# A change to a kernel

A Trainium2 kernel in raw Bass. Each change is traced through the code before it is run; then its result is given, and at the end why.

## The inputs

From the reference program:

~~~python
D_MODEL = 1024
BATCH = 1
SEQ = 256
DEPTH = 2
DEC_BATCH = 8
DEC_SEQ = 1
PAST_LEN = 1024
PAGE_SIZE = 128
N_META = 16
N_EVEN = (DEPTH + 1) // 2
N_ODD = DEPTH // 2
CHUNK = 128
RET_HEADS = 4
RET_DK = 64
RET_DV = 128
S5_WIDTH = 512
S5_GROUP = 16
S5_GROUPS = S5_WIDTH // S5_GROUP
S5_STATE = 64
RWKV_HEAD = 64
RWKV_WIDTH = 512
RWKV_HEADS = RWKV_WIDTH // RWKV_HEAD
LORA_W = 64
LORA_A = 64
LORA_G = 128
RWKV_PROJ = 3 * RWKV_WIDTH + LORA_W + LORA_A + LORA_G
RWKV_GN_EPS = 64e-5
MLA_HEADS = 8
Q_LORA = 384
KV_LORA = 256
QK_NOPE = 64
QK_ROPE = 32
V_HEAD = 64
MLA_WIDTH = MLA_HEADS * V_HEAD
MLA_SCALE = (QK_NOPE + QK_ROPE) ** -0.5
ROPE_THETA = 10000.0
N_EGROUPS = 4
E_PER_GROUP = 4
N_EXPERTS = N_EGROUPS * E_PER_GROUP
FINE_TOPK = 2
D_EXPERT = 256
DN_ALPHA = (2 * DEPTH) ** 0.25
DN_BETA = (8 * DEPTH) ** -0.25
EVEN_IN = 2 * RET_HEADS * RET_DK + 2 * RET_HEADS * RET_DV + S5_WIDTH
EVEN_OUT = RET_HEADS * RET_DV + S5_WIDTH
ODD_OUT = RWKV_WIDTH + MLA_WIDTH
~~~

The reference program's inputs, by name, type and shape:

~~~text
x_prompt: float32 [1, 256, 1024]
x_sample: float32 [8, 1, 1024]
state_ret: float32 [1, 8, 4, 64, 128]
state_s5_re: float32 [1, 8, 32, 64]
state_s5_im: float32 [1, 8, 32, 64]
state_wkv: float32 [1, 8, 8, 64, 64]
state_shift: float32 [1, 8, 1792]
cache_kv: float32 [80, 1, 128, 256]
cache_krope: float32 [80, 1, 128, 32]
page_table: int32 [8, 8]
meta_tokens: float32 [16, 1024]
ev_w_in: float32 [1, 1024, 2048]
ret_gn_g: float32 [1, 512]
ret_gn_b: float32 [1, 512]
s5_a_re: float32 [1, 32, 64]
s5_a_im: float32 [1, 32, 64]
s5_log_dt: float32 [1, 32]
s5_b_re: float32 [1, 32, 64, 16]
s5_b_im: float32 [1, 32, 64, 16]
s5_c_re: float32 [1, 32, 16, 64]
s5_c_im: float32 [1, 32, 16, 64]
s5_d: float32 [1, 512]
s5_w_glu: float32 [1, 512, 512]
s5_b_glu: float32 [1, 512]
ev_w_out: float32 [1, 1024, 1024]
od_w_in: float32 [1, 1024, 2464]
rwkv_mu: float32 [1, 1792]
rwkv_w0: float32 [1, 512]
rwkv_w2: float32 [1, 64, 512]
rwkv_a0: float32 [1, 512]
rwkv_a2: float32 [1, 64, 512]
rwkv_g2: float32 [1, 128, 512]
rwkv_k_k: float32 [1, 512]
rwkv_k_a: float32 [1, 512]
rwkv_r_k: float32 [1, 8, 64]
rwkv_gn_g: float32 [1, 512]
rwkv_gn_b: float32 [1, 512]
mla_q_norm: float32 [1, 384]
mla_w_qb: float32 [1, 384, 768]
mla_kv_norm: float32 [1, 256]
mla_w_uk: float32 [1, 256, 8, 64]
mla_w_uv: float32 [1, 256, 8, 64]
od_w_out: float32 [1, 1024, 1024]
ln1_g: float32 [2, 1024]
ln1_b: float32 [2, 1024]
ln2_g: float32 [2, 1024]
ln2_b: float32 [2, 1024]
moe_w_coarse: float32 [2, 1024, 4]
moe_b_coarse: float32 [2, 4]
moe_w_fine: float32 [2, 4, 1024, 4]
moe_b_fine: float32 [2, 4, 4]
moe_w_gate: float32 [2, 16, 1024, 256]
moe_w_up: float32 [2, 16, 1024, 256]
moe_w_down: float32 [2, 16, 256, 1024]
~~~

## The kernel

This version passes the check below. Parts that the changes do not touch are left out, as marked.

~~~python
import math
from contextlib import ExitStack
import numpy as np
import concourse.bass as bass
from concourse import mybir
F32 = mybir.dt.float32
I32 = mybir.dt.int32
ALU = mybir.AluOpType
ACT = mybir.ActivationFunctionType
AX = mybir.AxisListType
P = 128
D = 1024
# ... lines 13 to 15 left out
NT = NPR + NB
# ... lines 17 to 21 left out
RH, RDK, RDV = 4, 64, 128
SG_N, SC_N, SP_N = 32, 16, 64
GP = SG_N // 2
CL = 8
# ... lines 26 to 29 left out
WH, WD = 8, 64
# ... lines 31 to 35 left out
MH, NOPE, ROPE, VH = 8, 64, 32, 64
QL, KVL = 384, 256
# ... lines 38 to 131 left out
class Steps:
    def __init__(self, eng, own):
        self.eng, self.own, self.n = eng, own, {}
    def mark(self, ins, sem):
        ins.then_inc(sem, 1)
        self.n[sem.name] = self.n.get(sem.name, 0) + 1
    def do(self, ins, sem=None):
        sem = self.own if sem is None else sem
        self.mark(ins, sem)
        self.eng.wait_ge(sem, self.n[sem.name])
# ... lines 142 to 147 left out
def program(nc, a, outs):
    sems = {}
    with ExitStack() as ctx:
        def sb(name, shape, dt=F32):
            return ctx.enter_context(nc.sbuf_tensor(name, shape, dt))
        def sem(name):
            return ctx.enter_context(nc.semaphore(name))
        def ev(name):
            if name not in sems:
                sems[name] = sem(name)
            return sems[name]
# ... lines 159 to 168 left out
        v_full, v_free, a_full, a_free = sem("v_full"), sem("v_free"), sem("a_full"), sem("a_free")
        w_in = [sem(f"w_in{i}") for i in range(NSLOT)]
        dve_step, act_step, pool_step = sem("dve_step"), sem("act_step"), sem("pool_step")
        def dram(name, shape):
            return nc.dram_tensor(name, shape, F32, kind="Internal").ap()
        u_dram, y_dram = dram("u_tok_dram", [NT, 512]), dram("y_tok_dram", [NT, 512])
        srow_dram = dram("srow_dram", [NB, 1024])
        def cst(name):
            o, w = COFF[name]
            return CST[:, o:o + w]
# ... lines 179 to 181 left out
        def part(o, *dims):
            n = int(np.prod(dims))
            assert o + n <= SCRATCH, (o, dims)
            v = S[:, o:o + n]
            if len(dims) == 1:
                return v
            names = "abcd"[:len(dims)]
            return v.rearrange("p (" + " ".join(names) + ") -> p " + " ".join(names), **dict(zip(names[1:], dims[1:])))
# ... lines 190 to 196 left out
        eps = {1e-5: cst("eps")[:, 0:1], 64e-5: cst("eps")[:, 1:2], 1e-6: cst("eps")[:, 2:3]}
        QK, GATE, VF, UF = (part(o, 4, NT) for o in (M_QK, M_GATE, M_VF, M_UF))
# ... lines 199 to 226 left out
        OT, OSQ, OSD = part(M_R3, 4, NT), part(M_R3 + 1120, 4, NT), part(M_R3 + 2240, 4, NT)
# ... lines 228 to 265 left out
        s5_loads = [
            (A_RE, a["s5_a_re"][0].rearrange("(g two) s -> g (two s)", two=2)),
            (A_IM, a["s5_a_im"][0].rearrange("(g two) s -> g (two s)", two=2)),
            (LDT, a["s5_log_dt"].rearrange("l (g two) -> (l g) two", two=2)),
        ]
        for j, n in enumerate(("s5_b_re", "s5_b_im")):
            s5_loads.append((BRAW[:, j], a[n][0].rearrange("(g two) s c -> (two s) g c", two=2)))
        for j, n in enumerate(("s5_c_re", "s5_c_im")):
            for t in range(2):
                for two in range(2):
                    s5_loads.append((CN[:, j, t, two * SP_N:(two + 1) * SP_N],
                                     a[n][0].rearrange("(t g two) c s -> t two g c s", t=2, two=2)[t, two]))
        router_loads = []
        for l in range(2):
# ... lines 280 to 282 left out
            router_loads.append((RB[:, l, 0:4], a["moe_b_coarse"][l:l + 1, :].to_broadcast([P, 4])))
            router_loads.append((RB[:, l, 4:20], a["moe_b_fine"][l:l + 1].rearrange("l g e -> l (g e)").to_broadcast([P, 16])))
# ... lines 285 to 310 left out
            fills[S_ODO + j] = [(SLOT_view(SLOT, S_ODO + j, KD, 256), a["od_w_out"][0].rearrange("(k p) c -> p k c", p=P)[:, :, 256 * j:256 * j + 256])]
        def landed(n):
            return sum(16 * len(fills[m]) for m in range(n % NSLOT, n + 1, NSLOT))
# ... lines 314 to 319 stand in the diff
        XR, XK, XV = XM[:, 0:4], XM[:, 4:8], XM[:, 8:12]
        DIF = part(9520, RT_N, NT)
        SW, AS, KK = (part(9520 + 1120 * i, 4, NT) for i in range(3))
        TW, GX = part(12880, NT), part(13160, NT)
        GG, K2, CS, RTF, ATF, KTF, BTF, KLF, BLF, BON = (part(13440 + 1120 * i, 4, NT) for i in range(10))
        YW = CS
        E1, E2, E3 = (part(1120 * i, 4, NT) for i in range(3))
# ... lines 327 to 331 left out
        WKS = resv(0, 32, WD)
        SV5, SVV = part(30272, 5, WD), part(30592, 32)
        SAS, SYS = part(30624, 32), part(30656, 32)
        NTM, TM_, TTM, XX = (part(25664 + 1024 * i, 2, 4, P) for i in range(4))
        ST = part(29760, 2, 4, WD)
        AKT, RBT, RKT = (part(1024 * i, 2, 4, P) for i in range(3))
# ... lines 338 to 347 stand in the diff
        KRR, RT1, RT2 = part(6160, NT), part(6440, NT), part(6720, NT)
        Q96, K96 = part(18432, MH, NT), part(20672, MH, NT)
# ... lines 350 to 371 left out
        def odd_pe(pe, V, A, close, until, slot, used, to_fm, project, fm_sums, out_and_moe):
# ... lines 373 to 407 left out
            pe.wait_ge(ev("wkv_in"), 1)
            n_st = 0
            for tt, (c0, r) in enumerate(PT):
# ... lines 411 to 424 left out
                for par in range(2):
                    pe.wait_ge(ev("t_init"), 2 * tt + par + 1)
# ... lines 427 to 459 left out
                for h in range(WH):
                    ins = pe.matmul(heads(b, r)[64 * (h % 2):64 * (h % 2) + 64, h // 2, :], TA[:r, WD * h:WD * h + WD], RBT[:r, h % 2, h // 2, 0:r], start=True, stop=True)
# ... lines 462 to 465 left out
                for c in range(nch):
                    b = V.claim()
                    k = slice(WC * c, WC * c + rc)
                    for h in range(WH):
                        o, hs = slice(64 * (h % 2), 64 * (h % 2) + 64), slice(WD * h, WD * h + WD)
                        pe.matmul(b[o, WD * (h // 2):WD * (h // 2) + WD], TA[k, hs], BLK[k, hs], start=True, stop=True)
                        q = b[o, 256 + WD * (h // 2):256 + WD * (h // 2) + WD]
                        pe.matmul(q, BLK[k, hs], TV[k, hs], start=True, stop=False)
                        ins = pe.matmul(q, KLK[k, hs], VTK[k, hs], start=False, stop=True)
# ... lines 475 to 477 left out
                for h in range(WH):
                    o, hs = slice(64 * (h % 2), 64 * (h % 2) + 64), slice(WD * h, WD * h + WD)
                    q = heads(by, r)[o, h // 2, :]
                    pe.matmul(q, TV[:r, hs], RBT[:r, h % 2, h // 2, 0:r], start=(h < 2), stop=False, skip_group_check=True)
                    pe.matmul(q, VTK[:r, hs], RKT[:r, h % 2, h // 2, 0:r], start=False, stop=True, skip_group_check=True)
                until("gc")
                for c in range(nch):
# ... lines 485 to 489 left out
                    for h in range(WH):
                        o = slice(64 * (h % 2), 64 * (h % 2) + 64)
                        ins = pe.matmul(b[o, WD * (h // 2):WD * (h // 2) + WD], GTM[o, c, h // 2, :], ST[o, n_st % 2, h // 2, :], start=True, stop=True)
                    close(V, ins, "state")
                    for h in range(WH):
                        o = slice(64 * (h % 2), 64 * (h % 2) + 64)
# ... lines 496 to 501 left out
            for hp in range(4):
                ins = pe.transpose(b[0:WD, P * hp:P * hp + P], ST[:, n_st % 2, hp, :], ident)
# ... lines 504 to 506 left out
            for m in range(4):
                ins = pe.transpose(b[:, NB * m:NB * m + NB], YR8[0:NB, P * m:P * m + P], ident[:NB, :NB])
            close(V, ins, "yw_smp")
# ... lines 510 to 517 stand in the diff
            ukv = S_UKV
            uk, uv = SLOT_view(SLOT, ukv, 2, 512), SLOT_view(SLOT, ukv, 2, 512, 1024)
            slot(S_QB)
# ... lines 521 to 529 left out
            for h in range(MH):
# ... lines 531 to 538 left out
            for h in range(MH):
                until(f"q{h}")
                b = V.claim()
                close(V, pe.matmul(b[0:96, 0:NT], cst("perm32")[0:96, 0:96], Q96[0:96, h, :], start=True, stop=True), f"qr{h}")
            pe.wait_ge(ev("cnf_ready"), 1)
            for h in range(MH):
# ... lines 545 to 631 left out
            for q in range(NB // 2):
                b = V.claim()
                for sm in (2 * q, 2 * q + 1):
                    o, f = b[0:MH, KVL * (sm % 2):KVL * (sm % 2) + KVL], slice(MH * sm, MH * sm + MH)
# ... lines 636 to 641 left out
            for k in range(2):
                for sm in range(NB):
                    ins = pe.transpose(b[:, 64 * k + MH * sm:64 * k + MH * sm + MH], O8[0:MH, sm, P * k:P * k + P], ident[:MH, :MH])
# ... lines 645 to 647 left out
            for h in range(MH):
                o = slice(64 * (h % 2), 64 * (h % 2) + 64)
                for k in range(2):
                    ins = pe.matmul(b[o, NB * (h // 2):NB * (h // 2) + NB], uv[:, k, VH * h:VH * h + VH], OLT[:, k, h:64:MH], start=(k == 0), stop=(k == 1))
            close(V, ins, "yd_smp")
            used(ukv, V)
            until(f"yd{MH - 1}")
            out_and_moe(1, S_ODO)
            pe.wait_ge(ev("ln_done"), 4)
            for t, (c0, r) in enumerate(TT):
                for h in range(2):
                    b = V.claim()
# ... lines 660 to 666 stand in the diff
                b = V.take()
                s.do(dve.tensor_copy(SHO[0:NB + 1, P * q:P * q + P * n], b[0:NB + 1, 0:P * n]), v_free)
            s.mark(sub(DIF[:, :, 1:NPR], PR[:, :, 0:NPR - 1], PR[:, :, 1:NPR]), dve_step)
            s.mark(dve.tensor_scalar(DIF[:, :, 0], PR[:, :, 0], -1.0, None, ALU.mult), dve_step)
            b = V.take()
            s.do(sub(DIF[:, :, NPR:NT], b[:, 0:RT_N * NB].rearrange("p (m b) -> p m b", m=RT_N), PR[:, :, NPR:NT]), v_free)
            dve.wait_ge(dve_step, s.n["dve_step"])
            s.do(mul(DIF, DIF, bc(vec("rwkv_mu", 0, RT_N), [P, RT_N, NT], 2)))
            s.do(add(XM, DIF, PR), ev("xm_ready"))
            v4 = lambda name, w=NT: bc(vec(name, 0, 4), [P, 4, w], 2)
            until("as")
            s.do(mul(KK, XK, v4("rwkv_k_k")))
            s.do(mul(E1, KK, KK), ev("kk_sq_in"))
            s.do(dve.tensor_scalar(E3, AS, -1.0, None, ALU.add))
            s.do(mul(E3, E3, v4("rwkv_k_a")))
            s.do(dve.scalar_tensor_tensor(K2, E3, 1.0, XK, ALU.add, ALU.mult))
            for m in range(4):
                ins = dve.tensor_tensor_scan(CS[:, m, 0:NPR], cst("scan"), SW[:, m, 0:NPR], 0.0, ALU.mult, ALU.add)
                s.do(ins, ev("cs_ready") if m == 3 else None)
            s.do(sub(ATF[:, :, 0:NPR], CS[:, :, 0:NPR], SW[:, :, 0:NPR]))
            nf = NPR // WC
            chunks = lambda v: v[:, :, 0:nf * WC].rearrange("p m (c l) -> p m c l", l=WC)
            s.do(sub(chunks(KLF), chunks(CS), chunks(CS)[:, :, :, WC - 1:WC].to_broadcast([P, 4, nf, WC])))
            s.do(sub(KLF[:, :, nf * WC:NPR], CS[:, :, nf * WC:NPR], CS[:, :, NPR - 1:NPR].to_broadcast([P, 4, NPR - nf * WC])), ev("exp_in"))
            until("kk_sq")
            s.do(dve.tensor_scalar(E2, E2, 1e-12, None, ALU.max))
            s.do(dve.reciprocal(E2, E2))
            s.do(mul(KK, KK, E2))
            s.do(mul(E1, XR, v4("rwkv_r_k")))
            s.do(mul(E1, E1, K2), ev("bonus_in"))
            s.do(mul(BTF, KK, AS))
            cols = slice(NPR, NT)
            s.mark(dve.tensor_scalar(SMP[:, 0], KK[:, :, cols], -1.0, None, ALU.mult), dve_step)
# ... lines 700 to 704 left out
            for m in range(4):
                b = V.take()
                s.do(mul(BON[:, m, :], b[:, 0:NT], XV[:, m, :]), v_free)
            pc_ = slice(0, NPR)
            s.do(mul(RTF[:, :, pc_], RTF[:, :, pc_], XR[:, :, pc_]))
            s.do(dve.scalar_tensor_tensor(ATF[:, :, pc_], ATF[:, :, pc_], -1.0, KK[:, :, pc_], ALU.mult, ALU.mult))
# ... lines 711 to 713 left out
            s.do(mul(KTF[:, :, pc_], K2[:, :, pc_], KTF[:, :, pc_]), ev("wkv_in"))
            dve.wait_ge(ev("stores"), 16 * 8)
# ... lines 716 to 720 left out
            for tt, (c0, r) in enumerate(PT):
                for dst in (ATK, BLK, KLK, VTK):
                    empty(dst[:r, :], 512, r)
                def heads(b, n):
                    return b[:n, 0:4 * n].rearrange("p (h x) -> p h x", h=4)
                def mk(name):
                    return bc(cst(name)[:r, 0:r], [r, 4, r], 1)
                for par in range(2):
# ... lines 729 to 733 left out
                    for dst, name in ((AKT, "strictT"), (RBT, "inclT"), (RKT, "inclT")):
                        b = V.take()
                        s.do(mul(m_(dst), heads(b, r), mk(name)), v_free)
# ... lines 737 to 755 left out
                for c in range(nch):
                    s.do(mul(GTM[:, c], bc(cst("id64"), [P, 4, WD], 1), bc(PL[:, :, 4 * tt + c], [P, 4, WD], 2)))
                    b = V.take()
                    s.do(dve.tensor_copy(CCM[:, c], b[:, 256:512].rearrange("p (h x) -> p h x", h=4)))
                    s.do(add(GTM[:, c], GTM[:, c], b[:, 0:256].rearrange("p (h x) -> p h x", h=4)), v_free)
                for c in range(nch):
                    b = V.take()
# ... lines 763 to 789 stand in the diff
            for m in range(3):
                s.do(dve.scalar_tensor_tensor(QAN[:, m, :], QA[:, m, :], vec("mla_q_norm", m), MSD[:, 0], ALU.mult, ALU.mult), ev("qan_ready") if m == 2 else None)
            until("kv_var")
# ... lines 793 to 798 stand in the diff
            s.do(add(KRR, RT1, RT2), ev("krr_ready"))
            for q in range(4):
                b = V.take()
                s.do(dve.tensor_copy(WUKT[0:64, 2 * q:2 * q + 2, :], b[0:64, :].rearrange("p (h c) -> p h c", h=2)), v_free)
            ro = slice(64, 96)
            for h in range(MH):
                b = V.take()
                s.do(mul(RT2[ro], b[ro, 0:NT], cst("sinr")[ro]))
                s.do(mul(RT1[ro], Q96[ro, h, :], cst("cosr")[ro]))
                s.do(add(Q96[ro, h, :], RT1[ro], RT2[ro]), v_free)
            s.do(dve.tensor_copy(K96[ro], bc(KRR[ro], [32, MH, NT], 1)), ev("k96_rope"))
            for t, (c0, r) in enumerate(TT):
                empty(VM[:r, t, :], 512, r)
            for t, (c0, r) in enumerate(TT):
                empty(CT9[:r, t, :], 288, r)
            dve.wait_ge(ev("stores"), 16 * 10)
            empty(CS8[0:NB, :], 288, NB)
            b = V.take()
            s.do(dve.tensor_copy(C8T[0:96], b[0:96, 0:3 * NB].rearrange("p (k b) -> p k b", k=3)), v_free)
            b = V.take()
            s.do(dve.memset(QLP[0:96], 0.0))
            s.do(dve.tensor_copy(QLF[0:96, 0:2, :], b[0:96, 0:128].rearrange("p (k f) -> p k f", k=2)))
# ... lines 821 to 824 left out
            def take_scores(h):
                for t, (c0, r) in enumerate(PT):
                    b = V.take()
                    if c0:
                        s.do(dve.tensor_scalar(SCM[:r, h % 2, t, 0:c0], b[:r, 0:c0], SCALE, None, ALU.mult))
                    s.do(dve.scalar_tensor_tensor(SCM[:r, h % 2, t, c0:c0 + r], b[:r, c0:c0 + r], SCALE, cst("causal")[:r, 0:r], ALU.mult, ALU.add), v_free)
# ... lines 831 to 844 stand in the diff
                for half in range(2):
                    b = V.take()
                    o = SCS[0:64, 512 * half:512 * half + 512]
                    s.do(dve.tensor_copy(o, b[0:64, :]) if h == 0 else add(o, o, b[0:64, :]), v_free)
            b = V.take()
            s.do(add(SCS[0:64, PAST:PAST + NB], b[0:64, 0:NB], cst("curmask")[0:64, :]), v_free)
            s.do(dve.tensor_reduce(STS[0:64, 0:1], SCS[0:64, :], AX.X, ALU.max, negate=True))
            s.do(dve.tensor_scalar(STS[0:64, 0:1], STS[0:64, 0:1], SCALE, None, ALU.mult), ev("ss_ready"))
            dve.wait_ge(ev("ps_exp"), 1)
            s.do(dve.reciprocal(STS[0:64, 2:3], STS[0:64, 1:2]))
            s.do(dve.tensor_scalar(SCS[0:64, :], SCS[0:64, :], STS[0:64, 2:3], None, ALU.mult), ev("ps_ready"))
# ... lines 856 to 859 left out
            for q in range(NB // 2):
                b = V.take()
                s.do(dve.tensor_copy(O8[0:MH, 2 * q:2 * q + 2, :], b[0:MH, :].rearrange("p (s c) -> p s c", s=2)), v_free)
# ... lines 863 to 867 left out
            s.do(dve.tensor_copy(STS[:, 3:4], MIXS1[:, 0, NPR:NPR + 1]), ev("mix_ready"))
            out_and_moe(1)
# ... lines 870 to 872 left out
        def odd_act(act, A, s, empty, std, moe):
            for m in range(RT_N):
                empty(PR[:, m, :], NT)
            for m in range(3):
                empty(QA[:, m, :], NT)
# ... lines 878 to 883 left out
            for m in range(4):
                empty(SW[:, m, :], NT, ACT.Sigmoid, bias=vec("rwkv_w0", m))
            for m in range(4):
                empty(AS[:, m, :], NT, ACT.Sigmoid, bias=vec("rwkv_a0", m))
            for m in range(4):
                empty(GG[:, m, :], NT)
            for m in range(4):
                empty(E2[:, m, :], NT, ACT.Sqrt)
            act.wait_ge(ev("exp_in"), 1)
            act.activation(ATF[:, :, 0:NPR], ATF[:, :, 0:NPR], ACT.Exp, scale=-DECAY).then_inc(ev("exps"), 1)
            act.activation(KLF[:, :, 0:NPR], KLF[:, :, 0:NPR], ACT.Exp, scale=DECAY).then_inc(ev("exps"), 1)
            act.activation(RTF[:, :, 0:NPR], CS[:, :, 0:NPR], ACT.Exp, scale=-DECAY).then_inc(ev("exps"), 1)
            act.activation(KTF[:, :, 0:NPR], CS[:, :, 0:NPR], ACT.Exp, scale=DECAY).then_inc(ev("exps"), 1)
            act.activation(PL[:, :, 0:8], CS[:, :, WC - 1:8 * WC:WC], ACT.Exp, scale=-DECAY)
            act.activation(PL[:, :, 8], CS[:, :, NPR - 1], ACT.Exp, scale=-DECAY).then_inc(ev("exps"), 1)
            act.activation(SMP[:, 1], SW[:, :, NPR:NT], ACT.Exp, scale=-DECAY).then_inc(ev("exps"), 1)
# ... lines 900 to 907 stand in the diff
            for h in range(MH):
                empty(K96[0:64, h, :], NT, rows=64)
            def exps(h):
                for t, (c0, r) in enumerate(PT):
                    act.wait_ge(ev("s_ready"), 3 * h + t + 1)
                    p = SCM[:r, h % 2, t, 0:c0 + r]
                    act.activation(p, p, ACT.Exp, bias=STAT[:r, h % 2, t, 0:1], accum_out=STAT[:r, h % 2, t, 1:2]).then_inc(ev("p_exp"), 1)
            exps(0)
            for h in range(MH):
                if h < MH - 1:
                    exps(h + 1)
                for half in range(2):
                    if h:
                        act.wait_ge(*kt_read[h - 1, half])
                    for k in range(3):
                        empty(KT3[half][k][0:96, :], 512, rows=96)
                b = A.take()
                o = 64 * (h % 2)
                act.activation(MIXS1[o:o + 64, h // 2, 0:NPR], b[o:o + 64, 0:NPR], ACT.Copy).then_inc(a_free, 1)
            act.wait_ge(ev("ss_ready"), 1)
# ... lines 928 to 933 stand in the diff
            pool.wait_ge(ev("ln_done"), 2)
            pool.dma_start(WKS, a["state_wkv"][0].rearrange("b h (two i) j -> (b h two) i j", two=2)).then_inc(ev("smp2_in"), 16)
            pool.wait_ge(*mark["srow2"])
            pool.dma_start(srow2_dram, SROW2[0:NB, :]).then_inc(ev("srow2_out"), 16)
            pool.wait_ge(ev("srow2_out"), 16)
            for q in range(5):
# ... lines 940 to 950 stand in the diff
                    page = pool.value_load(PTAB[0:1, i:i + 1], min_val=0, max_val=a["cache_krope"].shape[0] - 1)
                    pool.dma_start(CK[:, sm, pg, 256:288], a["cache_krope"][bass.ds(page, 1), 0].rearrange("o p c -> p (o c)")).then_inc(ev(f"cache_krope_in{sm}"), 16)
        def odd_sp(sp, store, fill, over_capacity_sp):
            for n in range(S_OD + NSLOT, S_ODO):
                fill(n)
# ... lines 956 to 962 stand in the diff
            for n in range(S_ODO, S_ODO + 3):
                fill(n)
            sp.wait_ge(*mark["ct9"])
            for t, (c0, r) in enumerate(PT):
                store(outs[12][0, 0, c0:c0 + r, :], CT9[:r, t, 0:256])
                store(outs[14][0, 0, c0:c0 + r, :], CT9[:r, t, 256:288])
            sp.wait_ge(*mark["cs8"])
# ... lines 970 to 975 stand in the diff
                    page = sp.value_load(PTAB[0:1, i:i + 1], min_val=0, max_val=a["cache_kv"].shape[0] - 1)
                    sp.dma_start(CK[:, sm, pg, 0:256], a["cache_kv"][bass.ds(page, 1), 0].rearrange("o p c -> p (o c)")).then_inc(ev(f"cache_kv_in{sm}"), 16)
# ... lines 978 to 982 left out
            store(outs[0][0, 0:P - NM, :], YOUT[NM:P, 0, :])
            store(outs[0][0, P - NM:2 * P - NM, :], YOUT[:, 1, :])
            store(outs[0][0, 2 * P - NM:SEQ, :], YOUT[0:NM, 2, :])
            store(outs[1].rearrange("b s d -> (b s) d"), YOUT[NM:NM + NB, 2, :])
        @block.tensor
        def _(pe):
# ... lines 989 to 999 left out
            def to_fm(src, name, r_of=TT, tiles=4):
                for m in range(tiles):
                    b = V.claim()
                    for t, (c0, r) in enumerate(r_of):
                        ins = pe.transpose(b[:, c0:c0 + r], src[:r, t, P * m:P * m + P], ident[:r, :r])
                    close(V, ins, name)
            def project(n, m2, width, src, kt, ring, name, cols=None):
                b = ring.claim()
                w = SLOT_view(SLOT, n, kt, width)
                for k in range(kt):
                    ins = pe.matmul(b[:, 0:NT], w[:, k, P * m2:P * m2 + P], src[:, k, :], start=(k == 0), stop=(k == kt - 1))
# ... lines 1011 to 1123 left out
            for h in range(2):
                b = V.claim()
                for m in range(4):
                    src = QK if h == 0 else VF
# ... lines 1128 to 1151 left out
            def fm_sums(src, kmat, tiles, together, name, ready, ring=V):
                if ready:
                    pe.wait_ge(ev(ready), fm_sums.n.setdefault(ready, 0) + 1)
                    fm_sums.n[ready] += 1
                for m in range(tiles):
                    if m == 0 or not together:
                        b = ring.claim()
                    ins = pe.matmul(b[:, 0:NT], kmat, src[:, m, :], start=(m == 0 or not together), stop=(m == tiles - 1 or not together))
                    if m == tiles - 1 or not together:
                        close(ring, ins, name)
# ... lines 1162 to 1166 left out
            def over_capacity_pe(l):
                pe.wait_ge(ev("over_known"), l + 1)
                over = pe.value_load(OVER[0:1, l:l + 1], min_val=0, max_val=1)
                with pe.If(over > 0):
# ... lines 1171 to 1175 left out
                    with pe.Fori(0, NE) as e:
# ... lines 1177 to 1183 left out
                        pe.matmul(banks[6][:, 0:NT], cst("ones")[0:NE, :], XROW[0:NE, :], start=True, stop=True).then_inc(ev(f"x_full{l}"), 1)
# ... lines 1185 to 1191 left out
            def out_and_moe(l, s_out):
                mixr, mixs = ((MIXR, MIXS), (MIXR1, MIXS1))[l]
                pe.wait_ge(ev("mix_ready"), 2 * (l + 1))
                for j in range(4):
                    slot(s_out + j)
                    w = SLOT_view(SLOT, s_out + j, KD, 256)
                    for m2 in range(2):
                        b = V.claim()
                        for k in range(KD):
                            src = mixr[:, k, :] if k < 4 else mixs[:, k - 4, :]
# ... lines 1202 to 1286 left out
                def group(i, last):
# ... lines 1288 to 1296 left out
                    if not last:
# ... lines 1298 to 1314 left out
                fm_sums(RES, cst("ones"), KD, True, "ln_mean", None)
                fm_sums(LSQ, cst("ones"), KD, True, "ln_var", "ln_sq", A)
            out_and_moe(0, S_EVO)
            odd_pe(pe, V, A, close, until, slot, used, to_fm, project, fm_sums, out_and_moe)
        @block.vector
        def _(dve):
# ... lines 1321 to 1324 left out
            def empty(dst, width=None, rows=P):
                b = V.take()
                src = b[:rows, 0:width or int(np.prod(dst.shape[1:]))]
                s.do(dve.tensor_copy(dst, src if len(dst.shape) == 2 else src.rearrange("p (a b) -> p a b", a=dst.shape[1])), v_free)
            def mul(o, x, y):
                return dve.tensor_tensor(o, x, y, ALU.mult)
            def add(o, x, y):
# ... lines 1332 to 1339 stand in the diff
            b = V.take()
            s.do(dve.tensor_copy(CTT.rearrange("p j g c -> p (j g c)"), b[:, 0:512]), v_free)
            dve.wait_ge(ev("s5_in"), 16 * len(s5_loads))
# ... lines 1343 to 1345 left out
            dt = bc(row[2][:, 4:6], [GP, 2, SP_N], 2)
# ... lines 1347 to 1350 left out
            s.do(dve.tensor_scalar(t2, t1, 1.0 / (2 * math.pi), None, ALU.mult))
# ... lines 1352 to 1354 left out
            for c in (c1, c2, 2 * math.pi - c1 - c2):
                s.do(dve.scalar_tensor_tensor(t1, t2, -c, t1, ALU.mult, ALU.add))
            PI = 3.1415925
            s.do(dve.tensor_scalar(t2, t1, math.pi / 2, None, ALU.add))
            s.do(dve.tensor_scalar(t3, t2, PI, -2 * math.pi, ALU.is_gt, ALU.mult))
# ... lines 1360 to 1376 left out
            s.do(sub(t0, t0, t1))
# ... lines 1378 to 1386 left out
            def cmul(ore, oim, xr, xi, yr, yi, last=None, q1=q1, q2=q2):
                n, sh = int(np.prod(xr.shape[1:])), xr.shape
# ... lines 1389 to 1405 left out
            sh = [P, GP, CL + 1, SC_N]
# ... lines 1407 to 1417 left out
            for m in range(4):
                scale = RDK ** -0.5 if m < 2 else 1.0
# ... lines 1420 to 1439 left out
            ar = bc(PW[:, 0, CL, :], [P, 2, GP], 1)
            ai = bc(PW[:, 1, CL, :], [P, 2, GP], 1)
            q1, q2 = part(M_BB + 512, 256), part(M_BB + 768, 256)
            w1, w2 = q1[:, 0:2 * GP].rearrange("p (j g) -> p j g", j=2), q2[:, 0:2 * GP].rearrange("p (j g) -> p j g", j=2)
            for c in range(NCH):
# ... lines 1445 to 1448 left out
                s.mark(sub(nxt[:, 0], w1[:, 0], w2[:, 1]), dve_step)
                s.do(add(nxt[:, 1], w1[:, 1], w2[:, 0]))
            h0 = [HS[:, j, :, NCH:HCOL].rearrange("p g b -> p b g") for j in range(2)]
            ab = [bc(SV[:, j, :], [P, NB, GP], 1) for j in range(2)]
# ... lines 1453 to 1457 left out
            for m in range(4):
                b = V.take()
                s.do(dve.scalar_tensor_tensor(YF[:, m, :], UF[:, m, :], vec("s5_d", m), b[:, 0:NT], ALU.mult, ALU.add), v_free)
            until("glu")
            s.do(mul(MIXS, ZF, YF), ev("mix_ready"))
# ... lines 1463 to 1468 left out
            kd = cst("kdec").rearrange("p (t h) -> p t h", t=3)
            for t, (c0, r) in enumerate(PT):
                ins = mul(KDT[:r, t, :].rearrange("p (h d) -> p h d", h=RH), KTOK[:r, t, :].rearrange("p (h d) -> p h d", h=RH),
                          bc(kd[:r, t, :], [r, RH, RDK], 2))
                s.do(ins, ev("kdec_ready") if t == 2 else None)
            msk = cst("retmask").rearrange("p (h x) -> p h x", h=RH)
# ... lines 1475 to 1479 left out
            s.do(mul(TOUT, bc(KS, [P, 16, RDV], 2), bc(VS, [P, 16, RDV], 1)))
            s.do(dve.scalar_tensor_tensor(RETS, RETS, cst("gam"), TOUT, ALU.mult, ALU.add), ev("rets_ready"))
            s.do(mul(TOUT, RETS, bc(QS, [P, 16, RDV], 2)))
            s.do(dve.tensor_reduce(PARTO, TOUT.rearrange("p d v -> p v d"), AX.X, ALU.add), ev("parto_ready"))
            b = V.take()
# ... lines 1485 to 1502 stand in the diff
                b = V.take()
                s.do(dve.scalar_tensor_tensor(RES[:, :, :], bc(b[:, 0:NT], [P, KD, NT], 1), -1.0 / D, RES[:, :, :], ALU.mult, ALU.add), v_free)
# ... lines 1505 to 1508 left out
                s.do(mul(RES[:, :, :], RES[:, :, :], bc(LSD, [P, KD, NT], 1)))
                for m in range(KD):
                    ins = dve.tensor_scalar(XT[:, m, :], RES[:, m, :], vec(g, KD * l + m), vec(bias, KD * l + m), ALU.mult, ALU.add)
                    s.do(ins, ev("ln_done") if m == KD - 1 else None)
            layer_norm.n = 0
            def out_and_moe(l):
                for m in range(KD):
                    b = V.take()
                    s.do(dve.scalar_tensor_tensor(RES[:, m, :], XT[:, m, :], ALPHA, b[:, 0:NT], ALU.mult, ALU.add), v_free)
                layer_norm("ln1_g", "ln1_b", l, f"ln1_{l}")
                s.do(dve.tensor_scalar(RES[:, :, :], XT[:, :, :], ALPHA, None, ALU.mult))
# ... lines 1520 to 1526 left out
                rank = bc(cst("rank"), [P, 3, 4], 1)
                b4 = lambda v: v.to_broadcast([P, 3, 4])
# ... lines 1529 to 1532 left out
                def first_max(x, onehot, mx, tmp, tmp1, sem=None):
                    s.do(dve.tensor_reduce(mx, x, AX.X, ALU.max))
                    s.do(dve.tensor_tensor(tmp, x, b4(mx), ALU.is_equal))
                    s.do(mul(tmp, tmp, rank))
                    s.do(dve.tensor_reduce(tmp1, tmp, AX.X, ALU.max))
                    s.do(dve.tensor_tensor(onehot, tmp, b4(tmp1), ALU.is_equal), sem)
                lc = LG[:, :, 0:4]
                first_max(lc, R[0], r1[0], R[1], r1[1], ev("group_ready"))
                s.do(sub(R[2], lc, b4(r1[0])), ev("lc_shift"))
                dve.wait_ge(ev("lc_exp"), 2 * l + 1)
                s.do(dve.tensor_reduce(r1[2], R[2], AX.X, ALU.add))
# ... lines 1544 to 1547 left out
                s.do(dve.tensor_reduce(PLACE, POS, AX.X, ALU.add))
                s.do(dve.tensor_reduce(CNT[:, 0:1], CNT, AX.X, ALU.max))
                s.do(dve.tensor_scalar(OVER[:, l:l + 1], CNT[:, 0:1], CAP + 0.5, None, ALU.is_gt), ev("over_known"))
                for g in range(NG):
                    for t in range(3):
                        ins = dve.tensor_scalar(DSP[:, t, g, :], cst("iota"), PLACE[:, t:t + 1], R[0][:, t, g:g + 1], ALU.is_equal, ALU.mult)
# ... lines 1554 to 1576 left out
                def at(v, g):
# ... lines 1578 to 1583 left out
                def down_taken(e, i):
                    for h in range(2):
                        b = V.take()
                        y = at(YG, i)[:, 512 * h:512 * h + 512]
                        s.do(dve.tensor_copy(y, b[:, :]) if e == 0 else add(y, y, b[:, :]), v_free)
                def group(i, last):
# ... lines 1590 to 1596 left out
                    if not last:
                        pack_taken()
                    down_taken(3, i)
                free0, h0 = s.n["v_free"], s.n.get("h_ready", 0)
# ... lines 1601 to 1611 left out
                with dve.If(over > 0):
# ... lines 1613 to 1616 left out
                    dve.tensor_tensor(R[4], R[4], bc(PLACE, t34, 2), ALU.mult).then_inc(mine, 1)
                    dve.wait_ge(mine, 2)
                    mul(g4(XC), bc(R[0], [P, 3, 4, 4], 3), bc(R[4], [P, 3, 4, 4], 2)).then_inc(ev(f"x_comb{l}"), 1)
# ... lines 1620 to 1622 left out
                    with dve.Fori(0, NE) as e:
                        mul(XROW[0:NE, :], XCT[0:NE, :], ident[0:NE, bass.ds(e, 1)].to_broadcast([NE, NT])).then_inc(ev(f"x_row{l}"), 1)
# ... lines 1625 to 1633 left out
                            ins = add(RES[:, m, :], RES[:, m, :], banks[m][:, 0:NT])
                        ins.then_inc(mine, 1)
                        dve.wait_ge(mine, e * 2 + 4)
# ... lines 1637 to 1643 stand in the diff
            s = Steps(act, act_step)
            for dst, src in x_loads:
                act.dma_start(dst, src).then_inc(ev("x_in"), 16)
            for dst, src in s5_loads:
                act.dma_start(dst, src).then_inc(ev("s5_in"), 16)
            for dst, src in vec_loads:
                act.dma_start(dst, src).then_inc(ev("vec_in"), 16)
            def empty(dst, width, f=ACT.Copy, rows=P, **kw):
                b = A.take()
                return act.activation(dst, b[:rows, 0:width], f, **kw).then_inc(a_free, 1)
# ... lines 1654 to 1679 left out
            for q in range(8):
                b = A.take()
                act.activation(Y[0:HCOL, :, P * (q // 2):P * (q // 2) + P].rearrange("p t (g two c) -> p two g t c", two=2, c=SC_N)[:, q % 2],
# ... lines 1683 to 1686 left out
            for m in range(4):
                empty(YF[:, m, :], NT, ACT.Sigmoid, bias=vec("s5_b_glu", m))
            act.wait_ge(ev("y_out"), 32)
            for h in range(RH):
                empty(OT[:, h, 0:NPR], NPR)
            def std(sd, n, e, ring_tiles):
                for m in range(ring_tiles):
                    empty(sd[:, m, :], NT, ACT.Sqrt, scale=1.0 / n, bias=eps[e])
            std(OSD, RDV, 1e-5, 4)
            def ln_std():
                b = A.take()
                act.activation(LSD, b[:, 0:NT], ACT.Sqrt, scale=1.0 / D, bias=eps[1e-5]).then_inc(ev("lsd_ready"), 1)
# ... lines 1699 to 1738 left out
        def _(pool):
            s = Steps(pool, pool_step)
            for dst, src in router_loads:
                pool.dma_start(dst, src).then_inc(ev("router_in"), 16)
            for j, n in enumerate(("state_s5_re", "state_s5_im")):
                pool.dma_start(H0R[:, j, :], a[n][0].rearrange("b (g two) s -> (b g) (two s)", two=2)).then_inc(ev("h0_in"), 16)
            pool.wait_ge(ev("bb_ready"), 1)
            sh = [P, GP, CL, SC_N]
            bb = [BB[:, j].unsqueeze(2).to_broadcast(sh) for j in range(2)]
            w1, w2 = TP[:, 0], TP[:, 1]
            def powers(j):
                return PW[:, j, CL - 1::-1, :].rearrange("p l g -> p g l").unsqueeze(3).to_broadcast(sh)
            for o, (x, y, op) in enumerate(((0, 0, ALU.subtract), (0, 1, ALU.add))):
                for h in range(0, GP, 8):
                    g = slice(h, h + 8)
                    s.mark(pool.tensor_tensor(w1[:, g], bb[0][:, g], powers(x if o == 0 else 1)[:, g], ALU.mult), pool_step)
                    s.do(pool.tensor_tensor(w2[:, g], bb[1][:, g], powers(1 if o == 0 else 0)[:, g], ALU.mult))
                    last = o == 1 and h == 8
                    s.do(pool.tensor_tensor(BI[:, o, g], w1[:, g], w2[:, g], op), ev("bi_ready") if last else None)
# ... lines 1758 to 1764 left out
            for q in range(4):
                pool.dma_start(VS[q:P:4, :], srow_dram[:, 512:1024].rearrange("b (h v) -> b h v", v=RDV)).then_inc(ev("smp_in"), 16)
            pool.wait_ge(*mark["y_chunk"])
            pool.dma_start(RETS, a["state_ret"][0].rearrange("b h (q d) v -> (b h q) d v", q=4)).then_inc(ev("smp_in"), 16)
            odd_pool(pool, s)
        @block.sync
        def _(sp):
            out_n = [0]
            def store(dst, src):
                sp.dma_start(dst, src).then_inc(ev("stores"), 16)
                out_n[0] += 16
            def fill(n):
                if n >= NSLOT:
                    sp.wait_ge(*slot_done[n - NSLOT])
                for dst, src in fills[n]:
                    sp.dma_start(dst, src).then_inc(w_in[n % NSLOT], 16)
            def over_capacity_sp(l):
# ... lines 1782 to 1816 left out
            for j, n in enumerate((5, 7)):
                store(outs[n][0].rearrange("b (g two) s -> (b g) (two s)", two=2), HROW[:, j, :])
                store(outs[n - 1][0, 0].rearrange("(g two) s -> g (two s)", two=2), HROW[0:GP, 2 + j, :])
            sp.wait_ge(ev("rets_ready"), 1)
            store(outs[3][0].rearrange("b h (q d) v -> (b h q) d v", q=4), RETS)
            sp.wait_ge(*mark["ret_state"])
            store(outs[2][0, 0].rearrange("h d v -> d h v"), RSTO[0:RDK])
            for n in range(S_MOE[0] + 1, S_OD):
                fill(n)
            for n in range(S_OD, S_OD + NSLOT):
                fill(n)
            over_capacity_sp(0)
            odd_sp(sp, store, fill, over_capacity_sp)
            sp.wait_ge(ev("stores"), out_n[0])
_INS = ["x_prompt", "x_sample", "state_ret", "state_s5_re", "state_s5_im", "state_wkv", "state_shift", "cache_kv",
        "cache_krope", "page_table", "meta_tokens", "ev_w_in", "ret_gn_g", "ret_gn_b", "s5_a_re", "s5_a_im",
        "s5_log_dt", "s5_b_re", "s5_b_im", "s5_c_re", "s5_c_im", "s5_d", "s5_w_glu", "s5_b_glu", "ev_w_out",
        "od_w_in", "rwkv_mu", "rwkv_w0", "rwkv_w2", "rwkv_a0", "rwkv_a2", "rwkv_g2", "rwkv_k_k", "rwkv_k_a",
        "rwkv_r_k", "rwkv_gn_g", "rwkv_gn_b", "mla_q_norm", "mla_w_qb", "mla_kv_norm", "mla_w_uk", "mla_w_uv",
        "od_w_out", "ln1_g", "ln1_b", "ln2_g", "ln2_b", "moe_w_coarse", "moe_b_coarse", "moe_w_fine",
        "moe_b_fine", "moe_w_gate", "moe_w_up", "moe_w_down"]
_OUTS = [(1, SEQ, D), (NB, 1, D), (1, 1, RH, RDK, RDV), (1, NB, RH, RDK, RDV), (1, 1, SG_N, SP_N), (1, NB, SG_N, SP_N),
         (1, 1, SG_N, SP_N), (1, NB, SG_N, SP_N), (1, 1, WH, WD, WD), (1, NB, WH, WD, WD), (1, 1, RP), (1, NB, RP),
         (1, 1, NPR, KVL), (NB, 1, 1, KVL), (1, 1, NPR, ROPE), (NB, 1, 1, ROPE)]
def kernel(**inputs):
# ... lines 1842 to 1846 left out
    for name in _INS + ["consts"]:
        v = np.ascontiguousarray(inputs[name]) if name != "consts" else const_table()
        arrays[f"in_{name}"] = v
        args[name] = nc.dram_tensor(f"in_{name}", v.shape, _mybir.dt.from_np(v.dtype), kind="ExternalInput").ap()
    shapes = list(_OUTS)
    outs = [nc.dram_tensor(f"out_{i}", sh, F32, kind="ExternalOutput").ap() for i, sh in enumerate(shapes)]
    program(nc, args, outs)
    r = _run(nc, [arrays], core_ids=[0])
    return tuple(r.results[0][f"out_{i}"] for i in range(len(_OUTS)))
~~~

## The check

Each version is built for the chip and then run in the instruction-level simulator with its race detector on. The run must end, and the outputs must be finite and agree with the reference within bounds. A version can fail by a data race, a semaphore race, a deadlock, NaN or inf, wrong values, a read of memory that it has not written, or a refusal by the build. The simulator fills memory that was never written with NaN and refuses most reads of bytes that still belong to an earlier tile.

## Change 1, to the kernel above

~~~diff
--- before.py
+++ after.py
@@ -314,6 +314,8 @@
         kt_read = {}
         slot_done = {}
         mark = {}
+        def bc(v, shape, at):
+            return v.unsqueeze(at).to_broadcast(shape)
         block = ctx.enter_context(nc.Block())
         PR, QA, CKV, KRF = part(0, RT_N, NT), part(3920, 3, NT), part(4760, 2, NT), part(5320, NT)
         XM = part(5600, RT_N, NT)
@@ -338,10 +340,10 @@
         TA = part(3072, 512)
         ATK, BLK, KLK, VTK = (part(5600 + 512 * i, 512) for i in range(4))
         AK, TV, RE, GTM, CCM = part(9520, 512), part(10032, 512), part(10544, 4, P), part(11056, 4, 4, WD), part(12080, 4, 4, WD)
-        SWO = part(3072, WH, WD)
-        TS = part(9520, 32, WD)
-        YR8 = part(11600, 512)
-        OSQ1, OSD1 = E1, E2
+        SWO = part(15072, WH, WD)
+        TS = part(14560, 16, WD)
+        YR8 = part(14560, 512)
+        OSQ1, OSD1 = part(25872, 4, NT), part(26992, 4, NT)
         MIXR1, MIXS1 = part(28460, 4, NT), part(29580, 4, NT)
         CK = part(0, NB, NPG, 288)
         WUKT, QAN, MSQ, MSD = part(0, MH, KVL), part(2048, 3, NT), part(2888, 3, NT), part(5600, 2, NT)
@@ -510,8 +512,8 @@
             until("yw")
             until("yw_smp")
             fm_sums(YW, cst("blk"), 4, False, "hn_mean", None)
+            fm_sums(MSQ, cst("ones"), 3, True, "qa_var", "qa_sq", A)
             fm_sums(OSQ1, cst("blk"), 4, False, "hn_var1", "hn_sq", A)
-            fm_sums(MSQ, cst("ones"), 3, True, "qa_var", "qa_sq", A)
             fm_sums(MSQ, cst("ones"), 2, True, "kv_var", "kv_sq", A)
             b = V.claim()
             close(V, pe.matmul(b[:, 0:NT], cst("perm32"), KRF, start=True, stop=True), "kr_rope")
@@ -660,7 +662,7 @@
                     for i in range(4):
                         ins = pe.transpose(b[:r, P * i:P * i + P], XT[:, 4 * h + i, c0:c0 + r], ident)
                     close(V, ins, "y_rows")
-        def odd_dve(dve, V, s, until, empty, mul, add, sub, bc, head_norm, out_and_moe):
+        def odd_dve(dve, V, s, until, empty, mul, add, sub, centre, scale, out_and_moe):
             dve.wait_ge(ev("od_in"), 16 * len(od_loads))
             for q in range(0, RT_N, 4):
                 n = min(4, RT_N - q)
@@ -763,27 +765,13 @@
                     s.do(add(ST[:, (n_st + 1) % 2], b[:, 0:256].rearrange("p (h x) -> p h x", h=4), CCM[:, c]), v_free)
                     n_st += 1
             b = V.take()
+            dve.wait_ge(ev("sys_ready"), 2)
             s.do(dve.tensor_copy(SWO[0:WD], b[0:WD, :].rearrange("p (h x) -> p h x", h=WH)), v_free)
-            dve.wait_ge(ev("smp2_in"), 16 * 12)
-            sh = [P, 32, WD]
-            q_ = [bc(SV5[:, q, :], sh, 1) for q in range(5)]
-            s.do(mul(TS, WKS, q_[0]))
-            s.do(dve.tensor_reduce(SAS, TS, AX.X, ALU.add))
-            s.do(mul(WKS, WKS, q_[1]))
-            s.do(mul(TS, bc(SAS, sh, 2), q_[2]))
-            s.do(add(WKS, WKS, TS))
-            s.do(mul(TS, bc(SVV, sh, 2), q_[3]))
-            s.do(add(WKS, WKS, TS), ev("wks_ready"))
-            s.do(mul(TS, WKS, q_[4]))
-            s.do(dve.tensor_reduce(SYS, TS, AX.X, ALU.add), ev("sys_ready"))
             b = V.take()
             s.do(dve.tensor_copy(YW[:, :, NPR:NT], b[:, 0:4 * NB].rearrange("p (m b) -> p m b", m=4)), v_free)
+            s.do(mul(MSQ, QA, QA), ev("qa_sq"))
             until("yw")
-            head_norm(YW, OSQ1, OSD1, WD, "rwkv_gn_g", "rwkv_gn_b", YW, "hn_var1")
-            s.do(add(YW, YW, BON))
-            s.do(mul(MIXR1, YW, GG), ev("mix_ready"))
-            dve.wait_ge(ev("stores"), 16 * 10)
-            s.do(mul(MSQ, QA, QA), ev("qa_sq"))
+            centre(YW, OSQ1, WD)
             until("qa_var")
             s.do(mul(MSQ[:, 0:2], CKV, CKV), ev("kv_sq"))
             s.do(dve.reciprocal(MSD[:, 0], MSD[:, 0]))
@@ -793,6 +781,9 @@
             s.do(dve.reciprocal(MSD[:, 1], MSD[:, 1]))
             for m in range(2):
                 s.do(dve.scalar_tensor_tensor(CNF[:, m, :], CKV[:, m, :], vec("mla_kv_norm", m), MSD[:, 1], ALU.mult, ALU.mult), ev("cnf_ready") if m == 1 else None)
+            scale(YW, OSD1, "rwkv_gn_g", "rwkv_gn_b", YW, "hn_var1")
+            s.do(add(YW, YW, BON))
+            s.do(mul(MIXR1, YW, GG), ev("mix_ready"))
             b = V.take()
             s.do(mul(RT2, b[:, 0:NT], cst("sinr")), v_free)
             s.do(mul(RT1, KRF, cst("cosr")))
@@ -831,14 +822,14 @@
                     s.do(dve.tensor_reduce(STAT[:r, h % 2, t, 0:1], SCM[:r, h % 2, t, 0:c0 + r], AX.X, ALU.max, negate=True), ev("s_ready"))
             take_scores(0)
             for h in range(MH):
-                if h < MH - 1:
-                    take_scores(h + 1)
                 for t, (c0, r) in enumerate(PT):
                     dve.wait_ge(ev("p_exp"), 3 * h + t + 1)
                     st = STAT[:r, h % 2, t, :]
                     s.do(dve.reciprocal(st[:, 2:3], st[:, 1:2]))
                     p = SCM[:r, h % 2, t, 0:c0 + r]
                     s.do(dve.tensor_scalar(p, p, st[:, 2:3], None, ALU.mult), ev("p_ready") if t == 2 else None)
+                if h < MH - 1:
+                    take_scores(h + 1)
                 for j, (j0, rj) in enumerate(PT):
                     b = V.take()
                     s.do(dve.tensor_copy(PTS[:rj, j, j0:NPR], b[:rj, j0:NPR]), v_free)
@@ -900,8 +891,8 @@
             for tt, (c0, r) in enumerate(PT):
                 b = A.take()
                 act.activation(YW[:, :, c0:c0 + r], b[:, 0:4 * r].rearrange("p (h x) -> p h x", h=4), ACT.Copy).then_inc(a_free, 1)
+            empty(MSD[:, 0, :], NT, ACT.Sqrt, scale=1.0 / QL, bias=eps[1e-6])
             std(OSD1, WD, 64e-5, 4)
-            empty(MSD[:, 0, :], NT, ACT.Sqrt, scale=1.0 / QL, bias=eps[1e-6])
             empty(MSD[:, 1, :], NT, ACT.Sqrt, scale=1.0 / KVL, bias=eps[1e-6])
             for h in range(MH):
                 empty(Q96[0:96, h, :], NT, rows=96)
@@ -928,6 +919,12 @@
             act.activation(SCS[0:64, :], SCS[0:64, :], ACT.Exp, bias=STS[0:64, 0:1], scale=SCALE, accum_out=STS[0:64, 1:2]).then_inc(ev("ps_exp"), 1)
             moe(1)
         def odd_pool(pool, s):
+            def row_sums(dst, sem=None):
+                w = WD // 2
+                while w > 1:
+                    s.do(pool.tensor_tensor(TS[:, :, 0:w], TS[:, :, 0:w], TS[:, :, w:2 * w], ALU.add))
+                    w //= 2
+                s.do(pool.tensor_tensor(dst, TS[:, :, 0], TS[:, :, 1], ALU.add), sem)
             pool.wait_ge(*mark["out0"])
             for dst, src in od_loads:
                 pool.dma_start(dst, src).then_inc(ev("od_in"), 16)
@@ -940,11 +937,27 @@
                 for ih in range(2):
                     pool.dma_start(SV5[ih:P:2, q, :], srow2_dram[:, 512 * q:512 * q + 512].rearrange("b (h d) -> b h d", d=WD)).then_inc(ev("smp2_in"), 16)
             pool.dma_start(SVV, srow2_dram[:, 2560:3072].rearrange("b (x i) -> b x i", i=32)).then_inc(ev("smp2_in"), 16)
-            pool.wait_ge(ev("sys_ready"), 1)
+            pool.wait_ge(ev("wkv_in"), 1)
+            pool.wait_ge(ev("smp2_in"), 16 * 12)
+            sh = [P, 16, WD]
+            q_ = [bc(SV5[:, q, :], sh, 1) for q in range(5)]
+            for half in range(2):
+                hs = slice(16 * half, 16 * half + 16)
+                st, tt = WKS[:, hs, :], pool.tensor_tensor
+                s.do(tt(TS, st, q_[0], ALU.mult))
+                row_sums(SAS[:, hs])
+                s.do(tt(st, st, q_[1], ALU.mult))
+                s.do(tt(TS, bc(SAS[:, hs], sh, 2), q_[2], ALU.mult))
+                s.do(tt(st, st, TS, ALU.add))
+                s.do(tt(TS, bc(SVV[:, hs], sh, 2), q_[3], ALU.mult))
+                s.do(tt(st, st, TS, ALU.add), ev("wks_ready"))
+                s.do(tt(TS, st, q_[4], ALU.mult))
+                row_sums(SYS[:, hs], ev("sys_ready"))
             pool.dma_start(yrow_dram.rearrange("b (x i) -> b x i", i=32), SYS).then_inc(ev("yrow_out"), 16)
             pool.wait_ge(ev("yrow_out"), 16)
             pool.dma_start(YR8[0:NB, :], yrow_dram).then_inc(ev("yr8_in"), 16)
             pool.wait_ge(*mark["qlat"])
+            pool.wait_ge(ev("stores"), 16 * 10)
             for sm in range(NB):
                 for pg in range(NPG):
                     i = NPG * sm + pg
@@ -956,7 +969,7 @@
             sp.wait_ge(*mark["sho"])
             store(outs[10][0], SHO[0:1, :])
             store(outs[11][0], SHO[1:NB + 1, :])
-            sp.wait_ge(ev("wks_ready"), 1)
+            sp.wait_ge(ev("wks_ready"), 2)
             store(outs[9][0].rearrange("b h (two i) j -> (b h two) i j", two=2), WKS)
             sp.wait_ge(*mark["swo"])
             store(outs[8][0, 0].rearrange("h i j -> i h j"), SWO[0:WD])
@@ -970,6 +983,7 @@
             store(outs[13].rearrange("b l s c -> (b l s) c"), CS8[0:NB, 0:256])
             store(outs[15].rearrange("b l s c -> (b l s) c"), CS8[0:NB, 256:288])
             sp.wait_ge(*mark["qlat"])
+            sp.wait_ge(ev("stores"), 16 * 10)
             for sm in range(NB):
                 for pg in range(NPG):
                     i = NPG * sm + pg
@@ -1332,8 +1346,6 @@
                 return dve.tensor_tensor(o, x, y, ALU.add)
             def sub(o, x, y):
                 return dve.tensor_tensor(o, x, y, ALU.subtract)
-            def bc(v, shape, at):
-                return v.unsqueeze(at).to_broadcast(shape)
             for k in range(KD):
                 empty(XT[:, k, :])
             empty(VC[:, 0:NVEC])
@@ -1485,18 +1497,20 @@
             s.do(dve.tensor_copy(RSTO[0:RDK], b[0:RDK, :].rearrange("p (h v) -> p h v", h=RH)), v_free)
             b = V.take()
             s.do(dve.tensor_copy(OT[:, :, NPR:NT], b[:, 0:RH * NB].rearrange("p (h b) -> p h b", h=RH)), v_free)
-            def head_norm(x, sq, sd, n, g, bias, out, last):
+            def centre(x, sq, n):
                 for m in range(4):
                     b = V.take()
                     s.do(dve.scalar_tensor_tensor(x[:, m, :], b[:, 0:NT], -1.0 / n, x[:, m, :], ALU.mult, ALU.add), v_free)
                 s.do(mul(sq, x, x), ev("hn_sq"))
+            def scale(x, sd, g, bias, out, last):
                 until(last)
                 s.do(dve.reciprocal(sd, sd))
                 s.do(mul(x, x, sd))
                 for m in range(4):
                     s.do(dve.tensor_scalar(out[:, m, :], x[:, m, :], vec(g, m), vec(bias, m), ALU.mult, ALU.add))
             until("o_fm")
-            head_norm(OT, OSQ, OSD, RDV, "ret_gn_g", "ret_gn_b", OT, "hn_var")
+            centre(OT, OSQ, RDV)
+            scale(OT, OSD, "ret_gn_g", "ret_gn_b", OT, "hn_var")
             until("proj7")
             s.do(mul(MIXR, OT, GATE), ev("mix_ready"))
             def layer_norm(g, bias, l, tag):
@@ -1637,7 +1651,7 @@
                 layer_norm("ln2_g", "ln2_b", l, f"ln2_{l}")
             dve.wait_ge(ev("stores"), 16 * 6)
             out_and_moe(0)
-            odd_dve(dve, V, s, until, empty, mul, add, sub, bc, head_norm, out_and_moe)
+            odd_dve(dve, V, s, until, empty, mul, add, sub, centre, scale, out_and_moe)
         @block.scalar
         def _(act):
             A = Ring(act, AB, a_full, a_free)
~~~

### Trace

1. The hunks, in order.
 - `bc` is hoisted to program level.
 - SWO moves to 15072..15584, TS to 14560..15584, YR8 to 14560..15072, OSQ1 to 25872..26992 and OSD1 to 26992..28112.
 - PE: `qa_var` sums move ahead of `hn_var1`.
 - `odd_dve` gets `centre, scale`.
 - DVE: the sample WKV block and the wait `stores >= 160` before MSQ go. A wait `sys_ready >= 2` comes before SWO. MSQ is written earlier, and the scale part runs later.
 - DVE: score taking and normalising are swapped.
 - ACT: the MSD[0] and OSD1 square roots are swapped.
 - Pool: row sums and the sample WKV are added in two halves, with a `stores >= 160` wait before the page loads.
 - SP: `wks_ready >= 2`, and `stores >= 160` before its page loads.
 - The old `bc` is removed and `head_norm` is split.

2. Names and shapes. `bc` is defined before every block body, so both DVE and Pool see it. Each half is [P,16,64] = 1024 elements, and TS holds 16*64 = 1024. `row_sums` runs w = 32, 16, 8, 4, 2, then adds columns 0 and 1 into `SAS[:, hs]`, which is [P,16]. Each `s.do` waits for completion, so dependent Pool instructions are ordered. All operands are SBUF, as Pool requires. Counts: half 0 gives `wks_ready` 1 and `sys_ready` 1; half 1 gives 2 and 2. These match the consumers' waits.

3. Does Pool overwrite live K2? K2 is 14560..15680. Its last printed read is `s.do(mul(KTF..., K2..., KTF...), ev("wkv_in"))`, and Pool has `pool.wait_ge(ev("wkv_in"), 1)`. GG ends at 14560 and CS starts at 15680, so both neighbours are clear. `smp2_in` gets 1 + 10 + 1 = 12 DMAs, and 16*12 is the full count.

4. SWO overlaps TS in 15072..15584. DVE has `dve.wait_ge(ev("sys_ready"), 2)` before writing it, after the last TS read. YR8 is loaded after `yrow_out`, which follows the same point, and ends where SWO starts. No cycle appears: Pool's chain needs only `wkv_in` and its loads.

5. OSQ1 and OSD1 lie over NTM, TM_ and TTM (25664..28736). They are written only after `hn_mean`, which PE issues after the chunk loop. MIXR1 starts at 28460, above OSD1's end at 28112. MSQ is 2888..3728, over RKT's tail and TA (3072..3584). DVE writes it after taking the `yw_smp` bank, whose transposes PE completes after its reads of TA and RKT. SWO no longer sits there, so MSQ itself needs no store wait.

6. Ring order. PE closes A tiles as `qa_var`, `hn_var1`, `kv_var`; ACT empties MSD[0], then `std(OSD1...)`, then MSD[1]. They agree. DVE gives `qa_sq`, then takes `hn_mean` and gives `hn_sq`, then waits `qa_var`, gives `kv_sq`, waits `kv_var`, then `hn_var1`. Every request precedes its wait. CNF is now written before YW, BON and GG are last read. Its address is left out, so that overlap cannot be decided.

7. Attention. Trip 0 normalises p(0) after `p_exp` 1..3, which `exps(0)` supplies from `take_scores(0)`. Next comes `take_scores(1)`, then the PTS takes. The V sequence remains scores(h+1), then transposes(h), and trip 7 takes no further scores. No deadlock arises from the printed side.

8. Next, the `stores` counter. Every SP store adds 16 to one semaphore. Layer 0 gives six (four S5, RETS, RSTO), SHO gives 7 and 8, WKS is 9, SWO is 10, CT9 gives 11 to 16 and CS8 gives 17 and 18. A wait below the number that may be in flight identifies no particular store, unless the further stores are ordered after the wait or after the increments that it counts. The Trainium skill's DMA page states that completion is not FIFO per issuing engine, and that two in-flight DMAs sharing a semaphore can let a wait pass before the earlier has landed.

9. Can store 9 be in flight while DVE does `dve.wait_ge(ev("stores"), 16 * 8)`? Before the change, `wks_ready` came from DVE after that wait, so store 9 could not start earlier. Now Pool raises it after `wkv_in` 1 and `smp2_in`. DVE raises `wkv_in` before the wait on 128, and nothing makes Pool wait for SHO's stores. SP issues both SHO stores and then, at `wks_ready` 2, store 9, without waiting for 7 and 8. The 128 can therefore be made of six stores plus parts of 7, 8 and 9. Pool's two halves take a while, so ordinary timing probably hides it, but no edge orders it.

10. Is the same true of 160? The removed `dve.wait_ge(ev("stores"), 16 * 10)` stood before CT9 was written, which held back stores 11 to 16. The remaining DVE wait on 160 stands after the CT9 `empty` calls. SP gates CT9 stores only by `sp.wait_ge(*mark["ct9"])`; that mark's exact position is left out, but its name ties it to those writes. Stores 11 to 16 can then be issued while 9 and 10 are open, so their increments can meet DVE's 160.

11. The new waits on 160 in SP and Pool follow `qlat`. SP's comes in its own program after 18 stores have been issued, so 160 of 288 proves nothing about store 10 by itself. These waits protect SWO: CK is 8*8*288 = 18432 columns from 0 and covers 15072..15584. Should stores 11 and up fill in for store 10, the page DMA could overwrite SWO while it is being read. Any indirect edge through DVE's CS8 wait inherits the ambiguity of step 10.

12. Weighing. Arithmetic, ring order and the new buffer places hold on the printed lines; CNF's place remains open. The unclosed fault is that moving the WKV work to Pool and dropping DVE's early wait removed the gates that made thresholds 128 and 160 unambiguous. The first met is the 128 wait against store 9, then 160 against the CT9 stores. The values would probably come out right in a normal run, so the race detector is the likely reporter. The forecast is a semaphore race on `stores`. A pass remains possible if stores on one queue are treated as completing in order.

Verdict before the run: it fails with a semaphore race (chance of passing: 36 in 100).

### Result

The version failed with a semaphore race.

~~~text
SemaphoreRace: DVE (I-6679) waits for semaphore $194 stores >= 160, which can be met by SP (I-9606) (incremented it to 144), SP (I-9608) (incremented it to 160) and also by SP (I-9608) (incremented it to 160), SP (I-9616) (incremented it to 176): on hardware the wait may pass after either.
~~~

## Trying a fix

Step 10 found it: 144, 160 and 176 are stores 9 (WKS), 10 (SWO) and 11 (first CT9 store), meeting DVE's 160. SP must collect ten stores before issuing the eleventh, which also covers step 11; step 9's 128 needs the same before store 9.

~~~diff
--- before.py
+++ after.py
@@ -970,4 +970,5 @@
             store(outs[10][0], SHO[0:1, :])
             store(outs[11][0], SHO[1:NB + 1, :])
+            sp.wait_ge(ev("stores"), 16 * 8)
             sp.wait_ge(ev("wks_ready"), 2)
             store(outs[9][0].rearrange("b h (two i) j -> (b h two) i j", two=2), WKS)
@@ -976,4 +977,5 @@
             for n in range(S_ODO, S_ODO + 3):
                 fill(n)
+            sp.wait_ge(ev("stores"), 16 * 10)
             sp.wait_ge(*mark["ct9"])
             for t, (c0, r) in enumerate(PT):
~~~

At each new wait SP has issued exactly 8 or 10 stores, so the count is unambiguous, and every later increment is ordered after the counted ones. DVE's, Pool's and SP's other waits on 128 and 160 become sound. SP waits only for transfers already issued, so no cycle appears. The remaining risk is a hidden overlap at a left-out address, such as CNF's, or wrong values later. Chance of passing: 83 in 100.

The patched version passed the check.

The pass confirms that holding the CT9 stores until ten stores have landed clears the reported race; the patched version was not run on a chip. It cures the fault. "SP must collect ten stores" is too strong: the removed DVE wait, put back before CT9, would order them too. The 128 hunk was not tested alone, so that "needs the same" is unproven. SP gives up overlapping store groups.

## Why change 1 failed

An uncounted increment is safe if ordered after the wait, or after the increments that the wait counted; otherwise it races if it can fill in for one that the wait counted. The Trainium skill's DMA page says that completion is not FIFO. Before the change, DVE's early wait at 160, before `mul(MSQ, QA, QA)`, held back the CT9 stores. Without it, store 11's increment is ordered after neither DVE's wait at 160 before CS8 nor the increments of stores 9 and 10. A chip is exposed too: page loads into CK cover SWO's bytes, and an ambiguous 160 does not prove SWO was read. No run showed such corruption.

The trace in hindsight. The forecast was right, and step 10 decided it with step 8's count of the stores. Step 12 is not borne out in "The first met is the 128 wait": the message reports the wait at 160. Step 9's "nothing makes Pool wait for SHO's stores" is not supported: `pool.wait_ge(*mark["srow2"])` precedes loads that `smp2_in` counts, and the place of that mark is left out, so it may follow DVE's wait at 128. In the patched version SP waits for 128 before store 9. Step 10 relied on a left-out mark for CT9, now supported by I-9616. Step 6's doubt about CNF's place is covered only by the simulator pass.

To carry over. When a change deletes or moves a wait on a semaphore shared by many DMAs, recheck every later threshold on it: list which further DMAs can now be issued before that wait passes. Either hold those DMAs back until the wait has passed or the counted ones have landed, or give a DMA whose completion matters singly a semaphore whose full count is the awaited value.
